# A change to a kernel

A Trainium2 kernel in raw Bass. Each change is traced through the code before it is run; then its result is given, and at the end why.

## The inputs

From the reference program:

~~~python
D_MODEL = 1024
BATCH = 1
SEQ = 512
DEPTH = 1
N_GROUPS = 4
GROUP_WIDTH = D_MODEL // N_GROUPS
HEAD_DIM = 64
GROUP_HEADS = GROUP_WIDTH // HEAD_DIM
CONV_CH = GROUP_WIDTH
CONV_WIDTH = 3
NSA_HEADS = GROUP_HEADS
CMP_LEN = 32
CMP_STRIDE = 16
SLC_LEN = 64
N_SLC = 16
WINDOW = 512
CMP_HIDDEN = GROUP_WIDTH
MLA_HEADS = GROUP_HEADS
Q_LORA = 3 * GROUP_WIDTH // 4
KV_LORA = GROUP_WIDTH // 2
NOPE_DIM = HEAD_DIM
ROPE_DIM = HEAD_DIM // 2
V_DIM = HEAD_DIM
ROPE_THETA = 10000.0
SB_HEADS = GROUP_HEADS
N_BUCKETS = 32
MAX_DISTANCE = 128
D_FF = 4 * D_MODEL
Q_BLOCK = 128
EPS = 1e-6
A_SIZES = [CONV_CH] * 3
NSA_SIZES = [NSA_HEADS * HEAD_DIM] + [HEAD_DIM] * 6 + [3 * NSA_HEADS]
MLA_SIZES = [Q_LORA, KV_LORA, ROPE_DIM]
SB_SIZES = [SB_HEADS * HEAD_DIM] * 3
IN_SIZES = A_SIZES + NSA_SIZES + MLA_SIZES + SB_SIZES
IN_COLS = sum(IN_SIZES)
f32 = jnp.float32
RET_HEADS = 4
RET_DK = 128
RET_DV = 256
RET_CHUNK = 128
GLA_HEADS = 4
GLA_DK = 128
GLA_DV = 256
GLA_RANK = 16
def setup_inputs(seed=0):
    out = dict(first_inputs(seed))
    for name, value in second_inputs(seed + 1).items():
        if name != "x":
            out[name + "_2"] = value
    return out
def setup_inputs(seed=0):
    import zlib
    import numpy as np
    out = dict(_drawn_inputs(seed))
    spreads = {}
    factors = {'conv_b': 3.803,
     'nsa_q_norm': 7.627,
     'nsa_k_norm': 7.966,
     'mla_q_a_norm': 5.567,
     'mla_kv_norm': 3.912,
     'mla_q_norm': 6.123,
     'mla_k_norm': 5.59,
     'norm2_w': 2.71,
     'ret_norm_w_2': 28.0,
     'ret_norm_b_2': 64.0,
     'gla_b_alpha_2': 13.322,
     'gla_norm_w_2': 27.656,
     'attn_sinks_2': 45.512,
     'rel_bias': 3.444,
     'out_norm_w': 3.502,
     'norm_mix_pre_2': 4.314,
     'norm_mix_post_2': 8.0,
     'norm_ffn_pre_2': 7.184,
     'norm_ffn_post_2': 8.0}
    for name, (base, spread) in spreads.items():
        noise = np.random.default_rng([zlib.crc32(name.encode()), seed]).standard_normal(out[name].shape)
        drawn = base * np.exp(spread * noise) if base else spread * noise
        out[name] = __import__('jax').numpy.asarray(drawn.astype(out[name].dtype))
    for name, factor in factors.items():
        out[name] = (out[name] * factor).astype(out[name].dtype)
    return out
~~~

## The kernel

This version passes the check below. Parts that the changes do not touch are left out, as marked.

~~~python
from contextlib import ExitStack
import numpy as np
import concourse.bass as bass
from concourse import mybir
ALU = mybir.AluOpType
ACT = mybir.ActivationFunctionType
F32 = mybir.dt.float32
F32R = mybir.dt.float32r
AX = mybir.AxisListType.X
P = 128
T = 512
N_TAB = 2 * T
# ... lines 13 to 21 left out
HD = 64
N_BUCKETS = 32
QKD = 96
F1 = 4 * D // P
PARTS1 = (6, 12, 14)
MOST1, LAST1 = max(PARTS1), len(PARTS1) - 1
F2 = 2816 // P
# ... lines 29 to 34 stand in the diff
N_ST = NT - 1
RAW = 3
N_ALONE = PARTS1[0]
SPL = 3
PCOL = {}
def _columns():
    at = 0
    for name, n in (("norm1", 8), ("conv_w", 6), ("conv_b", 2), ("nsa_q", 1), ("nsa_k", 2), ("mla_qa", 2),
# ... lines 43 to 45 left out
        PCOL[name] = at
        at += n
    return at
NPCOL = _columns()
SWA_SLOPE = np.exp2(-8.0 * np.arange(1, 17) / 16)
SWA_HEAD = [[(2 * (c // 4) + hf) * 4 + c % 4 for hf in range(2)] for c in range(8)]
IN_PARTS = ("cq", "n2", "pre", "fpre") + tuple(("ret", h) for h in range(1, 4)) + tuple(("gla", h) for h in range(4))
def plan():
# ... lines 54 to 120 left out
    part, ends = together(("kvc", "ksw"))
# ... lines 122 to 175 left out
    part, ends = together([("up1", 0, 0)])
    run([("use_h", "n2"), part(0, KD), ("norm", "n2"), ("st_norm", "n2")] + ends)
    for step in [step for step in order if step[0] == "sb_scores"]:
        at = order.index(step)
# ... lines 180 to 184 left out
    def behind(step, moved):
        for m in moved:
            order.remove(m)
        at = order.index(step) + 1
# ... lines 189 to 221 left out
    part, ends = together([("rq", 0)])
# ... lines 223 to 240 left out
    for h in range(4):
        nxt = (("gq", h + 1), ("gk", h + 1)) if h < 3 else (("gate", 1, 0), ("wq", 0))
# ... lines 243 to 251 left out
        if h < 3:
            put(("gla_scale", h + 1))
        put(("gla_out", h))
    put(("gla_split", 3))
# ... lines 256 to 262 stand in the diff
    for i in range(rounds):
        here = filler[len(filler) * i // rounds:len(filler) * (i + 1) // rounds]
        if i >= 2:
            order.append(("swa_pv",) + groups[i - 2])
        if i < len(groups):
# ... lines 268 to 283 left out
    at = order.index(("swa_turn", 7, 1)) + 1
# ... lines 285 to 297 left out
    part, end = together([("fg", 0, 2)])
# ... lines 299 to 331 left out
RING, BEHIND = {}, {}
def place_weights():
    on, at = [(0, None)] * (2 * SPL), 0
    for n, i in enumerate(SPLIT):
# ... lines 336 to 339 left out
        for m, unit in enumerate(units):
            at = (at + at % size) % (2 * SPL)
# ... lines 342 to 346 left out
            at = (at + size) % (2 * SPL)
# ... lines 348 to 356 left out
        elif not paired and RAW in free:
# ... lines 358 to 384 left out
LAST_MLA = max(n for n, step in enumerate(ORDER) if step[0] == "att_scores" and step[1][0][0] == "mla")
for n, step in enumerate(ORDER):
# ... lines 387 to 392 left out
FIRST_LOADS = 2
U_WEIGHT = {"n1": "norm1", "n2": "norm2", "pre_u": "pre", "fpre": "fpre"}
SEMAPHORES = """x_in0 x_in1 x_in2 x_in3 x_back ones_set r_cols mask_in mixer_in kv_in ksw_in kr_in kr_turn kr_again mla_w zeros table_out const_in wqb_in misc_in late_in alibi_in alibi_s bias_in y_out
w_hi wa_hi w_lo slot_used v_chain s_chain sq_s sq_v rstd rstd_used
# ... lines 397 to 403 stand in the diff
        self.at = {}
        self.n = {}
        self.sem = {}
    def did(self, name, *key, by=1):
        self.n[name] = self.n.get(name, 0) + by
        assert (name, key) not in self.at, (name, key)
        self.at[(name, key)] = self.n[name]
        return self.sem[name], by
    def after(self, name, *key):
        v = self.at.get((name, key)) or self.known.get((name, key))
# ... lines 414 to 419 left out
def _program(ctx, nc, a, known):
    C = Counts(known)
    did, after = C.did, C.after
    for name in SEMAPHORES:
        C.sem[name] = ctx.enter_context(nc.semaphore(name))
# ... lines 425 to 431 left out
    def sb(name, shape, dt=F32):
        return ctx.enter_context(nc.sbuf_tensor(name, shape, dt))
    bank = [ctx.enter_context(nc.psum_tensor(f"bank{b}", [P, 512], F32)) for b in range(8)]
    with nc.sbuf_tensor("t3_lo", [P, KD, T], F32R) as t3_lo:
        pass
    x_sb = sb("x_sb", [P, KD, T])
# ... lines 438 to 447 left out
    with nc.sbuf_tensor("sq_parts", [P, 3, T], F32R) as sq_r:
# ... lines 449 to 456 left out
    with nc.sbuf_tensor("ret_a_lo", [P, 1280], F32R) as ret_a_lo:
        pass
    with nc.sbuf_tensor("ret_a_v", [P, 1280], F32) as ret_a_v:
# ... lines 460 to 463 left out
    def sa(name, shape, dt=F32):
        return area.enter_context(nc.sbuf_tensor(name, shape, dt))
# ... lines 466 to 474 left out
    def se(name, shape, dt=F32):
        return early.enter_context(nc.sbuf_tensor(name, shape, dt))
# ... lines 477 to 486 left out
    part = ExitStack()
    def sp_(name, shape, dt=F32):
        return part.enter_context(nc.sbuf_tensor(name, shape, dt))
# ... lines 490 to 497 left out
    def sm_(name, shape, dt=F32):
        return mla_first.enter_context(nc.sbuf_tensor(name, shape, dt))
# ... lines 500 to 511 left out
    def sn(name, shape, dt=F32):
        return nsa.enter_context(nc.sbuf_tensor(name, shape, dt))
# ... lines 514 to 547 left out
    def ret_parts(what, dt):
        with ExitStack() as s:
            return [s.enter_context(nc.sbuf_tensor(n + what, [P, k, T], dt)) for n, k in (("qf_", 2), ("kf_", 2), ("vt_", NT))]
# ... lines 551 to 557 left out
    def si(name, shape, dt=F32):
        return inner.enter_context(nc.sbuf_tensor(name, shape, dt))
# ... lines 560 to 565 left out
    def sg(name, shape, dt=F32):
        return fp.enter_context(nc.sbuf_tensor(name, shape, dt))
    decay = sg("decay", [P, 4, T])
    ret_a_hi = sg("ret_a_t", [P, 1280], F32R)
    ret_o = (mix_o, att_pt)
    fp.close()
    ga_t = sg("ga_t", [P, T], F32R)
    wa_hl = sg("wa_hl", [P, T], F32R)
    gscan = sg("gscan", [P, T])
    gmask = sg("gmask", [P, P])
    gk_i = sg("gk_i", [P, T])
    g_st = sg("g_st", [P, N_ST, 256])
    g_qs = sg("g_qs", [P, T])
    ga_tok = sg("ga_tok", [P, NT, 3 * GA], F32R)
    wa2 = gk_i
    fp.close()
    g_ln, g_b, g_eb, g_ed = att_l[:, 0], att_l[:, 1], att_l[:, 2], att_l[:, 3]
    g_x = g_ln
    tiles_of = lambda t: t.rearrange("p (m i) -> p m i", i=P)
# ... lines 585 to 594 stand in the diff
    inner.close()
    m_hl = [si("m_hi", [P, KD, T], F32R), si("m_lo", [P, KD, T], F32R)]
    w_extra = si("w_extra", [P, 2, 1024], F32R)
    inner.close()
    mixers.close()
    mixers.enter_context(nc.sbuf_tensor("up to w_late", [P, KD, T], F32))
    w_late = mixers.enter_context(nc.sbuf_tensor("w_late", [P, 2, 1024], F32R))
    mixers.close()
    w_hi, w_lo = [[t[:, r] for r in range(SPL)] + [w_extra[:, n], w_fourth[:, n], w_late[:, n]] for n, t in enumerate(w_ring)]
    f_acc = merged
    N_PE = 4
    hid2 = [si("hid2_hi", [P, MOST2, T], F32R), si("hid2_lo", [P, MOST2, T], F32R)]
    sig2, sig_g = si("sig2", [P, 2, T]), si("sig_g", [P, 2, T])
    x_t = si("x_t", [P, 10, T], F32R)
    w_more2 = si("w_more2", [P, 1024])
# ... lines 610 to 613 left out
    LEFT, RIGHT = halves_t
# ... lines 615 to 627 left out
    def quarter(name, m):
        at = RING[(name, m)]
        half = slice(at % 2 * 512, at % 2 * 512 + 512)
        return w_ring[0][:, at // 2, half], w_ring[1][:, at // 2, half]
# ... lines 632 to 636 left out
    in_rows = lambda t: t.rearrange("p a (b n) -> p (a b) n", b=2)
    t_units = [in_rows(t[:, 2 * n:2 * n + 2]) for t, k in ((u2_lo05, 3), (x_t, 5)) for n in range(k)]
    t_hl = {"n2": [[in_rows(t[:, 2 * n:2 * n + 2]) for n in range(4)] for t in (h_hi, h_lo)],
            "h3": [[in_rows(m_hl[1][:, 2 * n:2 * n + 2]) for n in range(4)],
                   [in_rows(t3_lo[:, 2 * n + 2:2 * n + 4]) for n in range(3)] + [w_extra[:, 0].rearrange("p (k n) -> p k n", k=4)]],
            "fpre": [t_units[0:4], t_units[4:8]]}
# ... lines 643 to 649 stand in the diff
    last_gates = [p for p in PAIR_LIST if p[0] == "pair3"][-1]
    u2_t, q_t, p6_t = [tmp[:, n // 2, halves_t[n % 2]] for n in range(3)]
    def x_quarter(key, k, which):
        if which in (T1, T2, T3, T4):
# ... lines 654 to 664 left out
    def pair_low(n, c):
        return after("hid_d" if by_vector(n, c) else "hid_p", n, c)
# ... lines 667 to 689 left out
    def full(name):
        b, _, k = tenants[name]
        return C.sem[f"bank_full{b}"], k + 1
# ... lines 693 to 695 left out
    def release(name):
        return C.sem[f"bank_free{tenants[name][0]}"], 1
    def ps(name):
        return bank[tenants[name][0]]
# ... lines 700 to 732 left out
    EPS_COL = {"eps": 0, "eps*64": 1, "eps*96": 2, "gn_eps": 3}
# ... lines 734 to 750 left out
        if key in UNNORMED:
            return r_h[0:parts, 0:cols]
        return rstd_t[0:(P if key[0] == "mk" else parts), ring_at[key] % 3, 0:cols]
    def h_free(eng, key):
        last = None
# ... lines 756 to 762 left out
        if last in PAIR_LIST:
            eng.wait_ge(*after("st_pe", last, 6))
# ... lines 765 to 773 left out
    def att(u):
        kind = u[0]
        if kind in ("slc", "win"):
            _, h, qt = u
            pb = HD * (h % 2)
# ... lines 779 to 781 left out
            return dict(q=nq[pb:pb + HD, h // 2, qt * P:(qt + 1) * P], k=k[pb:pb + HD, 0:(qt + 1) * P],
# ... lines 783 to 786 left out
                        bank_last=(kind == "win" and h % 2 == 1 and qt == NT - 1),
                        gate=gates[:, qt, g:g + 1])
        if kind == "mla":
            _, h, qt = u
            return dict(q=mq[:, h, qt * P:(qt + 1) * P], k=mk[:, h, 0:(qt + 1) * P], w=(qt + 1) * P,
                        factor=q_factor[:, qt, h:h + 1],
                        bias=causal[:, (NT - 1 - qt) * P:T],
                        v=[mv[:, kt, h * HD:(h + 1) * HD] for kt in range(qt + 1)],
                        out=("mla_o", h // 2), pb=HD * (h % 2), qt=qt, first=True, last=True,
                        bank_first=(h % 2 == 0 and qt == 0), bank_last=(h % 2 == 1 and qt == NT - 1), gate=None)
    def ret_qk(name):
        n = name[1] % 2
        return [t[:, n] for t in ((qf_hi, qf_lo, qf_v) if name[0] == "rq" else (kf_hi, kf_lo, kf_v))]
    def qk_ready(name):
        return after("qk_lo", name) if name in FROM_U else evacuated(name)
    def ret_tile(t, jt):
        return t[:, SB_OFF[jt]:SB_OFF[jt] + T - jt * P]
# ... lines 804 to 811 stand in the diff
        return att_l[:, 2 * (g % 2) + r // 2, r % 2 * 256:r % 2 * 256 + 256]
    def swa_small(what, g):
        return swa_t[:, what, 4 * g:4 * g + 4].rearrange("p (f j) -> p f j", f=2)
    SWA_MAX, SWA_NEG, SWA_SINK, SWA_SUM, SWA_DEN, SWA_INV = range(6)
# ... lines 816 to 820 left out
    att_at = {u: i for i, u in enumerate(att_order)}
    ATT_RING = 6
    def att_row(u):
# ... lines 824 to 826 left out
        return (x_sb if u[0] == "mla" else tmp)[:, r - 4], par[:, NPCOL + 4 * (r - 4):NPCOL + 4 * (r - 4) + 4]
# ... lines 828 to 833 left out
    SB_OFF = [0, 512, 896, 1152]
# ... lines 835 to 837 left out
    def _(pe):
# ... lines 839 to 848 left out
        def fill(name, ins, keep=False):
            b = tenants[name][0]
            ins.then_inc(C.sem[f"bank_full{b}"], 1)
            n_full[b] += 1
            if not keep:
                filled.append(b)
# ... lines 855 to 860 left out
        def mm(out, lhs, rhs, start, stop, **kw):
            return pe.matmul(out, lhs, rhs, start=start, stop=stop, **kw)
# ... lines 863 to 876 left out
        def down_halves(nm, nk, i0):
# ... lines 878 to 880 left out
            def rows(hf, k0, k1):
# ... lines 882 to 905 left out
        def ms(key, n_src):
# ... lines 907 to 927 left out
            if key[0] == "mq":
                for t in range(NT):
                    last = mm(out[:, t:t + 1], rhs[:, t * P:(t + 1) * P], one[0:parts, 0:1], True, True,
                              skip_group_check=True)
                fill(("ms", key), last)
                return
            rows = P if key[0] == "mk" else parts
# ... lines 935 to 942 left out
        for step in ORDER:
            stage = step[0]
            if stage == "bias_tables":
                pe.wait_ge(C.sem["misc_in"], 16 * N_MISC)
                pe.wait_ge(*after("bcast_v"))
                for n, (c0, p0) in enumerate(TAB):
                    rows = slice(p0, p0 + N_BUCKETS + 1)
# ... lines 950 to 953 left out
            elif stage == "out_end":
# ... lines 955 to 958 left out
                outs = [take(name + (hf,))[:, 0:T // 2] for hf in range(2)]
                sums = [take(("ms", "post", hf))[:, 0:T // 2] for hf in range(2)]
                def rows(hf, k0, k1):
# ... lines 962 to 982 left out
            elif stage == "r_cols":
# ... lines 984 to 987 left out
                for t in range(NT):
                    last = mm(out[:, t:t + 1], r_h[:, t * P:(t + 1) * P], ident[:, 0:1], True, True,
                              skip_group_check=True)
# ... lines 991 to 995 left out
            elif stage == "fmk":
# ... lines 997 to 1002 left out
                if only in (["left"], ["right"]):
                    hf = only == ["right"]
                    side, tail = halves_t[hf], (0,) * (1 - hf)
                    for k in range(k0, k1):
                        wsl = slice(k * P, (k + 1) * P)
                        pe.wait_ge(*after("u_hi", seen_h, k, *tail))
                        for name in names:
                            i = SLOTS[name][0]
                            o = ps(name)[:, side]
                            mm(o, w_hi[RING[i]][:, wsl], xh[k][:, side], k == 0 and not hf, False,
                               skip_group_check=True)
# ... lines 1014 to 1170 left out
            elif stage == "cmp_turn_h":
                pe.wait_ge(*after("cmp_v", "i"))
                out = take("cmp_h")
                for kv in range(2):
                    pe.wait_ge(*evacuated(("cmp_u", kv)))
                    for c in range(2):
                        last = mm(out[:, (2 * kv + c) * 32:(2 * kv + c + 1) * 32], cmp_t[:, kv, c * P:(c + 1) * P], cmp_i[:],
                                  True, True, skip_group_check=True)
# ... lines 1179 to 1191 left out
            elif stage == "cmp_bias":
# ... lines 1193 to 1196 left out
                for qt in range(NT):
                    last = mm(out[:, qt * n:(qt + 1) * n], cb_t[:, qt * P:(qt + 1) * P], flip4, True, True,
                              skip_group_check=True)
                fill("cmp_bias", last)
            elif stage == "cmp_scores":
# ... lines 1202 to 1205 left out
                for qt in range(NT):
                    for j in range(2):
                        for hf in range(2):
                            pb = HD * hf
                            last = mm(ps(("cmp_sc", hf))[:, (qt * 2 + j) * N_CMP:(qt * 2 + j + 1) * N_CMP],
                                      nq[pb:pb + HD, j, qt * P:(qt + 1) * P], cmp_k[pb:pb + HD, 1, 0:N_CMP],
                                      True, True, skip_group_check=True)
# ... lines 1213 to 1220 left out
            elif stage == "att_scores":
# ... lines 1222 to 1229 left out
                for u in step[1]:
                    A = att(u)
                    fill(("sc", u), mm(ps(("sc", u))[:, 0:A["w"]], A["q"], A["k"], True, True))
            elif stage == "att_turn":
                for u in step[1]:
                    A = att(u)
# ... lines 1236 to 1240 left out
            elif stage == "att_pv":
# ... lines 1242 to 1245 left out
                outs = [ps(A["out"])[A["pb"]:A["pb"] + HD, A["qt"] * P:(A["qt"] + 1) * P] for _, A in units]
# ... lines 1247 to 1253 left out
                for u, A in units:
                    pe.wait_ge(*evacuated(("pt", u)))
                n = len(units[0][1]["v"])
                for b in range(n):
                    for (u, A), out in zip(units, outs):
                        last = mm(out, A["v"][b], att_pt[:, att_at[u] % 2, b * P:(b + 1) * P],
                                  A["first"] and b == 0, A["last"] and b == n - 1)
                        if b == n - 1:
                            if A["bank_last"]:
                                fill(A["out"], last)
                            else:
                                last.then_inc(*did("att_done", u))
            elif stage == "swa_scores":
                _, c, g = step
                pe.wait_ge(*evacuated(("wk", 1)))
# ... lines 1269 to 1279 stand in the diff
                for j in range(2):
                    out = take(("swa_pt", c, g, j))
                    for hf in range(2):
                        row = swa_row(c, g, hf, j)
                        for b in range(swa(c, hf, 2 * g + j)["w"] // P):
# ... lines 1285 to 1287 left out
            elif stage == "swa_pv":
# ... lines 1289 to 1292 left out
                for j in range(2):
                    pe.wait_ge(*evacuated(("swa_pt", c, g, j)))
                    qt = 2 * g + j
                    sides = [swa(c, hf, qt) for hf in range(2)]
# ... lines 1297 to 1305 left out
            elif stage == "mla_v":
                pe.wait_ge(*after("rstd_used", "ckv"))
                pe.wait_ge(C.sem["wqb_in"], 16 * N_MLA)
                for n in range(2):
                    out = take(("mv", n))
                    for t in range(2):
                        tt = 2 * n + t
                        last = mm(out[:, t * 256:(t + 1) * 256], ckv[:, tt * P:(tt + 1) * P], wvb[:], True, True,
                                  skip_group_check=True)
# ... lines 1315 to 1323 left out
            elif stage == "sb_scores":
# ... lines 1325 to 1327 left out
                for h in (2 * pair, 2 * pair + 1):
                    pb = HD * (h % 2)
# ... lines 1330 to 1332 left out
                for h in (2 * pair, 2 * pair + 1):
                    fill(("z", h, kt), mm(ps(("z", h, kt))[:, 0:P], ident_r[:], sbm_r[:, 2], False, False,
                                          skip_group_check=True), keep=True)
            elif stage == "sb_exp":
                _, pair, kt = step
                w = T - kt * P
                for h in (2 * pair, 2 * pair + 1):
                    out = take_over(("r", h, kt), ("z", h, kt))
                    for j in range(NT - 1, kt, -1):
                        for half in (sb_hi, sb_lo):
                            mm(out[:, (j - kt) * P:w], sbm_r[:, 1], half[:, h % 2, SB_OFF[j]:SB_OFF[j] + T - j * P],
                               False, False, skip_group_check=True)
                    pe.wait_ge(*after("sb_lo", h, kt))
                    for half in (sb_hi, sb_lo):
                        last = mm(out[:, 0:w], sbm_r[:, 0], half[:, h % 2, SB_OFF[kt]:SB_OFF[kt] + w], False,
                                  half is sb_lo, skip_group_check=True)
                    fill(("r", h, kt), last)
            elif stage == "sb_pv":
# ... lines 1351 to 1354 left out
                for kt in range(NT):
                    w = T - kt * P
                    for h in (2 * pair, 2 * pair + 1):
                        pb = HD * (h % 2)
# ... lines 1359 to 1361 left out
            elif stage == "ret_scores":
# ... lines 1363 to 1367 left out
                ks = slice(jt * P, (jt + 1) * P)
                fill(("rs", h, jt), mm3(out[:, 0:T - jt * P], kh[:, ks], kl[:, ks], qh[:, jt * P:T], ql[:, jt * P:T],
                                        True, True))
            elif stage == "ret_pv":
                h = step[1]
                pe.wait_ge(*evacuated((("rv", h // 2), NT - 1)))
                pe.wait_ge(*after("ra_lo", h, NT - 1))
# ... lines 1375 to 1426 left out
                        fill(("last", c), mm(ps(("last", c))[:, 0:T // 2], ident[:], f_acc[:, c, halves_t[1]], False, True))
            elif stage == "gla_chunks":
                h = step[1]
                pe.wait_ge(*evacuated(("ga_s", h)))
                for e in range(2):
                    out = take(("gla_o", h, e))
                    for m in range(NT):
# ... lines 1434 to 1436 left out
                        if m:
                            pe.wait_ge(*evacuated(("kv", h, m - 1)))
                            last = mm(out[:, ms_], g_st[:, m - 1, e * P:(e + 1) * P], g_qs[:, ms_], False, True,
                                      skip_group_check=True)
                    fill(("gla_o", h, e), last)
    @block.scalar
    def _(act):
# ... lines 1444 to 1452 left out
        act.activation(w_hi[0][:, 512:1024], w_raw[:, 0, 512:1024], ACT.Copy).then_inc(*did("first_hi"))
# ... lines 1454 to 1458 left out
        def copy_out(name, dst, src_ap, scale=1.0):
            act.wait_ge(*full(name))
            act.activation(dst, src_ap, ACT.Copy, scale=scale).then_inc(*release(name))
# ... lines 1462 to 1471 left out
        def square(key, c):
            srcs, parts, cols, one, scale, eps, waits = norms[key]
# ... lines 1474 to 1490 left out
        def last_half_square(hf):
# ... lines 1492 to 1494 left out
            act.activation(f_acc[:, KD - 1, halves_t[hf]], ps(last_f + (hf,))[:, 0:T // 2], ACT.Copy).then_inc(*did("last_c", hf))
# ... lines 1496 to 1504 left out
        def post_rstd(hf):
            r_half = rstd("post")[:, halves_t[hf]]
            act.wait_ge(*full(("ms", "post", hf)))
            act.activation(r_half, ps(("ms", "post", hf))[:, 0:T // 2], ACT.Ln, scale=norms["post"][4],
                           bias=small[:, EPS_COL["eps"], 6:7]).then_inc(*release(("ms", "post", hf)))
            act.wait_ge(*evacuated(("ms", "post", hf)))
            act.activation(r_half, r_half, ACT.Exp, scale=-0.5).then_inc(*did("rstd", "post", hf))
        def norm(key):
            srcs, parts, cols, one, scale, eps, waits = norms[key]
# ... lines 1514 to 1522 left out
            if key == "fpost":
                act.wait_ge(*after("rstd_used", ring_order[ring_at[key] - 3]))
                for hf in range(2):
# ... lines 1526 to 1528 left out
                    act.activation(r_half, total, ACT.Ln, scale=scale,
                                   bias=small[:, EPS_COL[eps], 6:7]).then_inc(*did("last_r", hf))
                    act.wait_ge(*after("last_r", hf))
                    act.activation(total, r_half, ACT.Exp, scale=-0.5).then_inc(*did("rstd", key, hf))
# ... lines 1533 to 1536 left out
            if key[0] == "mq":
                factor = q_factor[:, :, key[1]]
                act.activation(factor, ps(("ms", key))[:, 0:NT], ACT.Ln, scale=scale,
                               bias=small[:, EPS_COL[eps], 6:7]).then_inc(*release(("ms", key)))
                act.wait_ge(*evacuated(("ms", key)))
                act.activation(factor, factor, ACT.Exp, scale=-0.5).then_inc(*did("rstd", key))
                return
            rows = P if key[0] == "mk" else parts
# ... lines 1545 to 1550 left out
            act.activation(rstd(key), ps(("ms", key))[0:rows, 0:cols], ACT.Ln, scale=scale,
                           bias=small[0:rows, e, 6:7]).then_inc(*release(("ms", key)))
            act.wait_ge(*evacuated(("ms", key)))
            act.activation(rstd(key), rstd(key), ACT.Exp, scale=-0.5).then_inc(*did("rstd", key))
        def ready(name, c=None):
# ... lines 1556 to 1562 stand in the diff
            act.wait_ge(*after("st_s", name, {1: 2, 2: 4, 3: 3, 4: 4}[s]))
            act.wait_ge(*slot_done[BEHIND[(name, m)]])
            act.activation(quarter(name, m)[0], s_of(name, s), ACT.Copy).then_inc(*did("st_hi", name, m))
        def raw_hi(name, m):
            b = SLOTS[name][0]
# ... lines 1568 to 1570 left out
            act.activation(quarter(name, m)[0], raw(i)[:, c0:c0 + 512], ACT.Copy).then_inc(*did("wq_hi", name, m))
        def slots_hi(*slots):
            for i in slots:
                act.wait_ge(*landed(i))
                act.wait_ge(*slot_done[BEHIND[i]])
                act.activation(w_hi[RING[i]], raw(i), ACT.Copy).then_inc(*did("wa_hi", i))
        def pair_c11(name):
            r1_free(act, name, 0)
            act.wait_ge(*after("st_pe", name, Q_W12))
            act.activation(r1[:, 0, LEFT], ps((name, "a"))[:, 0:T // 2], ACT.Relu).then_inc(*release((name, "a")))
        def pair_left(name):
# ... lines 1582 to 1585 left out
            act.activation(hid1[0][:, name[2]], r1[:, 0], ACT.Copy).then_inc(*did("hid_s", ("up1", name[1], name[2])))
# ... lines 1587 to 1592 left out
        def pair_p6(name):
            old = pair_before(name)
            if old is not None:
                act.wait_ge(*after("st_u2", old))
            act.wait_ge(*after("st_pe", name, Q_S2))
            act.activation(p6_t, ps((name, "b"))[:, 0:T // 2], ACT.Copy).then_inc(*release((name, "b")))
        def gate_left(name):
            gate_free(act, name)
            act.wait_ge(*after("st_pe", name, Q_W12))
            act.activation(gate_rows(name)[1][:, LEFT], ps((name, "a"))[:, 0:T // 2], ACT.Sigmoid).then_inc(*did("sg", name, 0))
        def gate_right(name):
            g, s, u = gate_rows(name)
            act.wait_ge(*evacuated((name, "c")))
            act.activation(s[:, RIGHT], g[:, RIGHT], ACT.Sigmoid).then_inc(*did("sg", name, 1))
        def gate_high(name):
            act.wait_ge(*after("prod2", name))
            act.activation(hid2[0][:, name[2]], gate_rows(name)[0], ACT.Copy).then_inc(*did("hid_s2", name))
        def last_gate(name):
            act.wait_ge(*after("prod_d2", name, "gate"))
            act.activation(pair_half(name, "c"), gate_rows(name)[0][:, RIGHT], ACT.Sigmoid).then_inc(*did("sg", name, 1))
            for b, side in (("c", RIGHT), ("d", LEFT)):
                act.wait_ge(*after("prod_d2", name, b))
                act.activation(hid2[0][:, name[2], side], pair_half(name, b), ACT.Copy).then_inc(*did("hid_s2", name, b))
        def gates_left(name):
            act.wait_ge(*after("o_ready", 2, KD - 1))
            act.wait_ge(*after("st_pe", name, Q_W12))
            act.activation(gate3[:, name[2], LEFT], ps((name, "a"))[:, 0:T // 2], ACT.Sigmoid).then_inc(*release((name, "a")))
        def gates_right(name):
            act.wait_ge(*evacuated((name, "c")))
            g = gate3[:, name[2], RIGHT]
            act.activation(g, g, ACT.Sigmoid).then_inc(*did("sg", name, 0))
        def gates_second(name):
            act.wait_ge(*evacuated((name, "d")))
            g = gate3[:, name[2] + 1]
            act.activation(g, g, ACT.Sigmoid).then_inc(*did("sg", name, 1))
        def gates_phase(pairs):
# ... lines 1629 to 1647 left out
            act.wait_ge(*after("st_pe", pairs[-1], Q_W22))
            act.dma_start(x_sb[:, 2:KD], a["park"][:, 2:KD]).then_inc(C.sem["x_park"], 16)
            gates_second(pairs[-1])
        def pair_phase(pairs):
# ... lines 1652 to 1654 left out
            up = pairs[0][0] == "pair"
# ... lines 1656 to 1690 left out
        for step in ORDER:
            stage = step[0]
            if stage == "st_norm":
# ... lines 1694 to 1696 left out
                act.activation(r_bank[key][0][:], r_h[:], ACT.Copy).then_inc(*did("st_r", key))
            elif stage == "t3_split":
                act.wait_ge(*after("swa_n", 7, 1))
                for t in (T2, T1, T3, T4):
                    act.wait_ge(*after("st_t", "h3", t))
                    act.activation(t_hl["h3"][0][t], t_sum["h3"][t], ACT.Copy).then_inc(*did("st_xhi", "h3", ("t", t)))
            elif stage in ("st_split", "st_all"):
                key = step[1]
                for t in (T1, T2, T3, T4):
                    if stage == "st_all":
                        slots_hi(*{T1: ACT_HI[0:1], T3: ACT_HI[1:2]}.get(t, ()))
                    act.wait_ge(*after("st_t", key, t))
                    act.activation(t_hl[key][0][t], t_sum[key][t], ACT.Copy).then_inc(*did("st_xhi", key, ("t", t)))
                if stage == "st_all":
                    slots_hi(ACT_HI[2])
            elif stage == "st_x":
# ... lines 1713 to 1715 left out
                for n, (c0, side) in enumerate((X11, X21, X22)):
                    act.activation(x_hi[:, c0:c0 + 4, side], h_norm[key][:, c0:c0 + 4, side], ACT.Copy)\
                       .then_inc(*did("st_xhi", key, n))
# ... lines 1719 to 1729 left out
            elif stage == "sq_parts":
                key = step[1]
                act.wait_ge(*after("sq_v", key, len(norms[key][0]) - 1))
                act.activation(sum_high(key), sq_sum[:], ACT.Copy).then_inc(*did("sq_hi", key))
# ... lines 1734 to 1737 left out
            elif stage == "apply_h":
                for c in range(KD):
                    act.wait_ge(*(after("rstd_used", step[1]) if c == KD - 1 else after("h_t", step[1], c)))
                    act.activation(h_hi[:, c], tmp[:, c % 2], ACT.Copy).then_inc(*did("h_hi", step[1], c))
# ... lines 1742 to 1763 left out
            elif stage == "fm":
                name = step[1]
                key = name[0] if isinstance(name, tuple) else name
                if key == "up1":
# ... lines 1768 to 1771 left out
                    act.activation(hid1[0][:, c], r1[:, n % 2], ACT.Copy).then_inc(*did("hid_s", name))
                elif name in FROM_U:
                    hi, lo, v = ret_qk(name)
                    act.wait_ge(*evacuated(name))
                    act.activation(hi, v, ACT.Copy).then_inc(*did("qk_hi", name))
                elif key in ("rq", "rk"):
# ... lines 1778 to 1780 left out
                    act.activation(ret_qk(name)[0], ps(name)[:], ACT.Copy).then_inc(*did("qk_hi", name))
# ... lines 1782 to 1786 left out
                elif key == "gk":
                    copy_out(name, kf[:, name[1] % 2], ps(name)[:])
# ... lines 1789 to 1798 left out
                    n = sig_at[name]
                    act.wait_ge(*full(name))
                    act.wait_ge(*evacuated(sig_user(n - 2)))
                    functions("sigmoid")
                    act.activation(sig[:, n % 2], ps(name)[:], ACT.Sigmoid).then_inc(*release(name))
# ... lines 1804 to 1810 stand in the diff
                    act.dma_start(kv_raw[0:HD, 1], att_l[HD:P, 0]).then_inc(C.sem["kv_in"], 16)
# ... lines 1812 to 1819 stand in the diff
                    if n >= 2:
                        act.wait_ge(*evacuated(("fu", 0, n - 2)))
                    functions("sigmoid")
                    act.activation(sig_g[:, n % 2], sig2[:, n % 2], ACT.Sigmoid).then_inc(*did("gate_s", name))
            elif stage == "tm":
                _, _, name, _, s, ns = step
                if s < ns - 1:
                    continue
                if name[0] == "rv":
                    act.wait_ge(*full((("down1", LAST1, KD - 1), ("ret_o", 1, 1))[name[1]]))
                    for t in range(NT):
                        act.wait_ge(*after("rv_m", name, t))
                        for g in range(2):
                            gs = slice(g * 256, (g + 1) * 256)
                            ins = act.activation(vt_hi[:, t, gs], ps((name, t))[:, gs], ACT.Identity, bias=v_mean[:, t, g:g + 1])
                        ins.then_inc(*did("rv_hi", name, t))
# ... lines 1836 to 1838 left out
                for t in range(NT):
# ... lines 1840 to 1843 left out
                    elif name == "wv":
                        if t == 0:
                            act.wait_ge(C.sem["x_park"], 16 * N_PARK)
# ... lines 1847 to 1849 left out
                        act.activation(wv[:, t], ps((name, t))[:, 0:256], ACT.Copy).then_inc(*did("ga_hi", t))
                    else:
                        copy_out((name, t), vt[:, t], ps((name, t))[:])
                if name == "v1":
                    act.wait_ge(*evacuated(("v1", NT - 1)))
                    act.activation(gates, v1[:, :, 384:396], ACT.Exp, scale=-1.0).then_inc(*did("cmp_s", "g"))
# ... lines 1856 to 1879 left out
            elif stage == "cmp_turn":
# ... lines 1881 to 1884 left out
                act.activation(sbm_r[:], sbm[:], ACT.Copy).then_inc(*did("sb_r"))
            elif stage == "att_scores":
                functions("exp_ln")
                for u in step[1]:
                    A = att(u)
# ... lines 1890 to 1897 left out
                    else:
                        act.activation(L, L, ACT.Exp, bias=sm[:, 1:2], accum_out=sm[:, 2:3]).then_inc(*did("att_exp", u))
            elif stage == "att_turn":
                for u in step[1]:
                    A = att(u)
# ... lines 1903 to 1909 left out
            elif stage == "att_pv":
                for u in step[1]:
                    A = att(u)
# ... lines 1913 to 1915 left out
            elif stage == "swa_scores":
                _, c, g = step
                if (c, g) == (0, 0):
                    act.wait_ge(C.sem["alibi_in"], 16)
# ... lines 1920 to 2029 left out
                    act.activation(x_sb[:, c, halves_t[1]], ps(("last", c))[:, 0:T // 2], ACT.Copy).then_inc(*did("last_x", c))
# ... lines 2031 to 2042 left out
    def _(dve):
        def chain(ins):
            ins.then_inc(C.sem["v_chain"], 1)
            C.n["v_chain"] = C.n.get("v_chain", 0) + 1
            dve.wait_ge(C.sem["v_chain"], C.n["v_chain"])
        def own(name, *key):
            dve.wait_ge(*after(name, *key))
        def split(t, hi, lo, *event):
            chain(dve.tensor_copy(hi, t))
            dve.tensor_tensor(lo, t, hi.bitcast(F32), ALU.subtract).then_inc(*did(*event))
            own(*event)
# ... lines 2054 to 2067 left out
        def scaled(key, dst, src, w, parts=P):
# ... lines 2069 to 2111 left out
            dve.tensor_tensor(lo, s_of(name, s), hi.bitcast(F32), ALU.subtract).then_inc(*did("st_lo", name, m))
# ... lines 2113 to 2132 left out
        def pair_c12(name, last=False):
# ... lines 2134 to 2178 left out
                    dve.wait_ge(C.sem["x_park"], 16 * N_PARK)
                chain(dve.tensor_tensor(to, a_hi, b_hi, ALU.subtract))
                chain(dve.tensor_tensor(to, to, a_lo, ALU.add))
                dve.tensor_tensor(to, to, b_lo, ALU.subtract).then_inc(*did("st_t", "h3", t))
# ... lines 2183 to 2185 left out
                chain(dve.tensor_tensor(to, a_hi, t_sum["h3"][first], ALU.subtract))
                dve.tensor_tensor(to, to, a_lo, ALU.add).then_inc(*did("st_t", "h3", t))
        def pair_phase(pairs):
# ... lines 2189 to 2227 left out
            for b, side in (("c", RIGHT), ("d", LEFT)):
                own("prod_d2", last, b)
                own("hid_s2", last, b)
                hi, lo = [h[:, last[2], side] for h in hid2]
# ... lines 2232 to 2239 left out
            dve.tensor_tensor(t_sum[key][t], a, b, ALU.subtract).then_inc(*did("st_t", key, t))
        def t_low(key, t):
            own("st_xhi", key, ("t", t))
            hi, lo = t_hl[key][0][t], t_hl[key][1][t]
            dve.tensor_tensor(lo, t_sum[key][t], hi.bitcast(F32), ALU.subtract).then_inc(*did("st_xlo", key, ("t", t)))
# ... lines 2245 to 2270 left out
        for step in ORDER:
# ... lines 2272 to 2299 left out
            elif stage == "t3_split":
                for t in (T2, T1, T3, T4):
                    own("st_xhi", "h3", ("t", t))
                    dve.tensor_tensor(t_hl["h3"][1][t], t_sum["h3"][t], t_hl["h3"][0][t].bitcast(F32), ALU.subtract)\
                       .then_inc(*did("st_xlo", "h3", ("t", t)))
# ... lines 2305 to 2333 left out
            elif stage == "u_half":
# ... lines 2335 to 2339 left out
                dve.scalar_tensor_tensor(out=u_of[key][1][c][:, side], in0=norms[key][0][c][:, side],
                                         scalar=col(U_WEIGHT[key], c), in1=u_of[key][0][c].bitcast(F32)[:, side],
                                         op0=ALU.mult, op1=ALU.subtract).then_inc(*did("h_ready", key, c, *tail))
# ... lines 2343 to 2381 left out
            elif stage == "fm":
# ... lines 2383 to 2404 left out
                    dve.wait_ge(*evacuated(name))
                elif name == "cqr":
                    dve.wait_ge(*full(name))
                    own("zeros")
# ... lines 2409 to 2414 stand in the diff
                    v = conv_t[:, 0, 2:2 + T]
                    if key == "ac":
                        if c == 0:
                            chain(dve.memset(conv_t, 0.0))
# ... lines 2419 to 2426 left out
                elif name in FROM_U:
                    dve.wait_ge(*full(name))
                    hi, lo, v = ret_qk(name)
# ... lines 2430 to 2432 left out
                    dve.tensor_tensor(lo, v, hi.bitcast(F32), ALU.subtract).then_inc(*did("qk_lo", name))
                elif key in ("rq", "rk"):
                    hi, lo, v = ret_qk(name)
                    own("qk_hi", name)
                    dve.tensor_tensor(lo, ps(name)[:], hi.bitcast(F32), ALU.subtract).then_inc(*release(name))
                elif key == "wout":
# ... lines 2439 to 2442 left out
                    dve.tensor_tensor(x_sb[:, c], ps(name)[:], x_sb[:, c], ALU.add).then_inc(*release(name))
# ... lines 2444 to 2459 left out
                elif key == "br":
                    _, b, m = name
                    dve.wait_ge(*full(name))
                    if b == 2 and m >= G_ALONE:
                        pair, e = ("pair3", 0, m - m % 2), m % 2
                        dve.wait_ge(*after("sg", pair, e))
# ... lines 2466 to 2503 left out
            elif stage == "tm" and step[2][0] == "rv":
# ... lines 2505 to 2515 left out
                for t in range(NT):
# ... lines 2517 to 2519 left out
                    dve.tensor_scalar(v_mean[:, t], v_mean[:, t], -1 / 256, None, ALU.mult).then_inc(*did("rv_m", name, t))
# ... lines 2521 to 2530 left out
            elif stage == "ga_turn":
                own("wa_hi2")
                rows = slice(2 * GA, 3 * GA)
                dve.tensor_tensor(wa_hl[rows], wa2[rows], wa_hl[rows].bitcast(F32), ALU.subtract).then_inc(*did("wa_lo"))
# ... lines 2535 to 2686 left out
                                                       ps(("swa_sc", c, g, hf))[:, 256 * j:256 * j + A["w"]], A["bias"],
# ... lines 2688 to 2774 left out
                                      ret_tile(ret_a_hi, j).bitcast(F32), ALU.subtract).then_inc(*did("ra_lo", h, j))
# ... lines 2776 to 2882 left out
                    dve.wait_ge(C.sem["x_park"], 16 * (N_PARK + 2))
# ... lines 2884 to 2944 left out
            pool.tensor_tensor(g[:, RIGHT], g[:, RIGHT], s[:, RIGHT], ALU.mult).then_inc(*did("g_right", name))
# ... lines 2946 to 2948 left out
            pool.tensor_tensor(g, g, u, ALU.mult).then_inc(*did("prod2", name))
# ... lines 2950 to 3017 left out
        for hf, chunks in enumerate((range(KD - 2), range(N_PE, KD - 1))):
# ... lines 3019 to 3172 left out
    at = np.concatenate([[0], np.cumsum(sizes)])
    ab, ac, au, nq, kc, vc, ks, vs, kw, vw, ng, cq, ckv, kr, sq, sk, sv = [
        w1[:, at[i]:at[i + 1]] for i in range(len(sizes))]
# ... lines 3176 to 3198 left out
    at = np.concatenate([[0], np.cumsum(sizes)])
# ... lines 3200 to 3247 left out
    parts = [cols(v["norm1_w"][0]),
             np.concatenate([cols(v["conv_w"][0, k]) for k in range(3)], 1), cols(v["conv_b"][0]),
             twice(v["nsa_q_norm"][0]), twice(v["nsa_k_norm"][0, 0]),
             v["nsa_k_norm"][0, 1:3].reshape(P, 1),
             cols(v["mla_q_a_norm"][0]), cols(v["mla_kv_norm"][0]), stacked(v["mla_q_norm"][0]),
             stacked(v["mla_k_norm"][0]), cols(v["out_norm_w"][0]), cols(v["norm2_w"][0]),
# ... lines 3254 to 3258 left out
    return np.ascontiguousarray(np.concatenate(parts, axis=1).astype(f))
# ... lines 3260 to 3294 left out
~~~

## The check

Each version is built for the chip and then run in the instruction-level simulator with its race detector on. The run must end, and the outputs must be finite and agree with the reference within bounds. A version can fail by a data race, a semaphore race, a deadlock, NaN or inf, wrong values, a read of memory that it has not written, or a refusal by the build. The simulator fills memory that was never written with NaN and refuses most reads of bytes that still belong to an earlier tile. The race detector takes semaphore waits and drains, with what follows from them, as order. Queue order serves between TensorE's matmuls and transposes, except in the row-tile case below; on another engine it does not order a compute instruction's write after an earlier compute instruction's read, whatever the distance. It also counts as data races, when nothing orders them, two engines on one PSUM bank and 32-partition quadrant, reads included; two matmuls from different row tiles of one tiling mode into one bank and quadrant; and two Pool instructions in which different Q7 cores both read or both write the same 16 partitions, the cores being counted from each operand's start partition. A wait on an engine's compute instruction covers its earlier compute instructions. Most reads of SBUF or PSUM bytes last written under another tensor's name are refused, padding included.

## Change 1, to the kernel above

~~~diff
--- before.py
+++ after.py
@@ -29,6 +29,7 @@
 PARTS2 = (7, 8, 7)
 MOST2, LAST2 = max(PARTS2), len(PARTS2) - 1
 GC = 64
+SWA_RING = 2
 G_ALONE = 2
 T1, T2, T3, T4 = range(4)
 GA = 16
@@ -256,7 +257,7 @@
     filler = branch(1, whole=quarters)[4:]
     run([F(("wk", c)) for c in range(2)] + filler[:4])
     del filler[:4]
-    for c, at in ((1, 0), (2, 3), (3, 5), (4, 8), (5, 10), (6, 13), (7, 15)):
+    for c, at in ((1, 0), (2, 2), (3, 4), (4, 7), (5, 9), (6, 11), (7, 14)):
         filler[4 * at:4 * at] = quarters(("wq", c))
     groups = [(c, g) for c in range(8) for g in range(2)]
     rounds = len(groups) + 2
@@ -397,7 +398,7 @@
 h_t h_hi hy_hi u_hi h_ready bcast_v gate_v sq_hi sq_lo cmpx cmp_s cmp_v att_n att_exp att_p att_done
 mla_k mla_q sb_sp sb_r sb_lo sb_exp conv_y p_conv hid_s hid x_ready ret_done
 o_ready o_hi m_ready gla_v gla_s gla_done gla_t gate_s swa_neg swa_m swa_n swa_s swa_p swa_done table last_t last_x last_sum last_f last_r last_c last_l last_y first_hi first_lo
-st_h st_t st_xhi st_xlo st_s st_hi st_lo st_pe st_u2 st_q st_c22 hid_p hid_d st_r wq_hi sg prod2 prod_d2 g_right hid_s2 hid_p2 x_park ga_hi wa_hi2 wa_lo qk_hi qk_lo rv_hi rv_m ra_hi ra_lo""".split()
+st_h st_t st_xhi st_xlo st_s st_hi st_lo st_pe st_u2 st_q st_c22 hid_p hid_d st_r wq_hi sg prod2 prod_d2 g_right hid_s2 hid_p2 x_park swq_hi ga_hi wa_hi2 wa_lo qk_hi qk_lo rv_hi rv_m ra_hi ra_lo""".split()
 class Counts:
     def __init__(self, known):
         self.known = known
@@ -585,10 +586,18 @@
     gk_t = att_pt[:, 0].rearrange("p (m k) -> p m k", m=NT)
     ga_m = att_pt[:, 1].rearrange("p (m i) -> p m i", m=NT)
     inner.close()
+    with nc.sbuf_tensor("wq_hi", [P, 8, T], F32R) as wq_hi:
+        pass
     wq = si("wq", [P, 8, T])
-    wk = si("wk", [P, 2, T])
+    wk_hi = si("wk_hi", [P, 2, T], F32R)
     wv = x_sb[:, 0:2].rearrange("p a (t c) -> p (a t) c", c=256)
-    alibi = si("alibi", [P, 16, 256])
+    alibi = si("alibi", [P, 2 * SWA_RING, 256])
+    alibi_one = si("alibi_one", [P, 256])
+    wk_lo = si("wk_lo", [P, 2, T], F32R)
+    si("up to wq_lo", [P, 768])
+    with nc.sbuf_tensor("t4_sum", [P, 4, 256], F32) as t4_sum:
+        pass
+    wq_lo = si("wq_lo", [P, SWA_RING, T], F32R)
     w_more3 = si("w_more3", [P, 1024])
     swa_t = r_h[:, 0:64].rearrange("p (a b) -> p a b", a=8)
     swa_o = wq
@@ -643,7 +652,7 @@
     h_norm = {"n2": x_norm, "fpre": merged}
     t_sum = {"n2": [in_rows(x_sums[:, 2 * n:2 * n + 2]) for n in range(4)]}
     t_sum["fpre"] = [in_rows(sig[:]), w_more2[:].rearrange("p (k n) -> p k n", k=4)] * 2
-    t_sum["h3"] = [in_rows(x_sb[:, 2 * n + 2:2 * n + 4]) for n in range(3)] + [alibi[:, 12:16]]
+    t_sum["h3"] = [in_rows(x_sb[:, 2 * n + 2:2 * n + 4]) for n in range(3)] + [t4_sum[:]]
     KEY_OF = {"pair": "n2", "pair3": "h3", "pair2": "fpre"}
     u_of["h3"] = lin_src["h"]
     gate3 = swa_o
@@ -804,8 +813,11 @@
     def swa(c, hf, qt):
         pb, lo = HD * hf, max(0, qt - 1)
         kv = 2 * (c // 4) + hf
-        return dict(q=wq[pb:pb + HD, c, qt * P:(qt + 1) * P], k=wk[pb:pb + HD, c // 4, lo * P:(qt + 1) * P],
-                    w=(qt + 1 - lo) * P, bias=alibi[:, 2 * c + hf, (0 if qt else P):2 * P],
+        rows, qs, ks = slice(pb, pb + HD), slice(qt * P, (qt + 1) * P), slice(lo * P, (qt + 1) * P)
+        qh, ql = wq_hi[rows, c, qs], wq_lo[rows, c % SWA_RING, qs]
+        kh, kl = wk_hi[rows, c // 4, ks], wk_lo[rows, c // 4, ks]
+        return dict(parts=((qh, kh), (qh, kl), (ql, kh)),
+                    w=(qt + 1 - lo) * P, bias=alibi[:, 2 * (c % SWA_RING) + hf, (0 if qt else P):2 * P],
                     v=[wv[:, kt, kv * HD:(kv + 1) * HD] for kt in range(lo, qt + 1)], pb=pb)
     def swa_row(c, g, hf, j):
         r = 2 * hf + j
@@ -1269,11 +1281,13 @@
                 pe.wait_ge(*evacuated(("wq", c)))
                 outs = [take(("swa_sc", c, g, hf)) for hf in range(2)]
                 for j in range(2):
-                    for hf in range(2):
-                        A = swa(c, hf, 2 * g + j)
-                        last = mm(outs[hf][:, 256 * j:256 * j + A["w"]], A["q"], A["k"], True, True, skip_group_check=True)
-                        if j == 1:
-                            fill(("swa_sc", c, g, hf), last)
+                    sides = [swa(c, hf, 2 * g + j) for hf in range(2)]
+                    for part in range(3):
+                        for hf, A in enumerate(sides):
+                            last = mm(outs[hf][:, 256 * j:256 * j + A["w"]], *A["parts"][part], part == 0, part == 2,
+                                      skip_group_check=True)
+                            if (j, part) == (1, 2):
+                                fill(("swa_sc", c, g, hf), last)
             elif stage == "swa_turn":
                 _, c, g = step
                 pe.wait_ge(*after("swa_p", c, g))
@@ -1556,7 +1570,7 @@
             act.wait_ge(*after(name, c))
         def distance_bias(c):
             for k in (2 * c, 2 * c + 1):
-                act.activation(alibi[:, k], alibi[:, 15], ACT.Copy, scale=float(SWA_SLOPE[SWA_HEAD[c][k % 2]]))\
+                act.activation(alibi[:, k % (2 * SWA_RING)], alibi_one[:], ACT.Copy, scale=float(SWA_SLOPE[SWA_HEAD[c][k % 2]]))\
                    .then_inc(*did("alibi_s", k))
         def sum_hi(name, s):
             m = Q_OF_S[s]
@@ -1804,7 +1818,8 @@
                 elif key == "wq":
                     if name[1] == 0:
                         act.wait_ge(*full(("gla_o", 3, 1)))
-                    copy_out(name, wq[:, name[1]], ps(name)[:], scale=HD ** -0.5)
+                    act.wait_ge(*full(name))
+                    act.activation(wq_hi[:, name[1]], ps(name)[:], ACT.Copy, scale=HD ** -0.5).then_inc(*did("swq_hi", name))
                 elif name == "kvc":
                     act.wait_ge(*evacuated(name))
                     act.dma_start(kv_raw[HD:P, 0, 0:T - 1], kv_raw[0:HD, 0, 1:T]).then_inc(C.sem["kv_in"], 16)
@@ -1812,8 +1827,9 @@
                 elif key == "wk":
                     if name[1] == 0:
                         act.wait_ge(*after("o_ready", 1, KD - 1))
-                        act.dma_start(alibi[:, 15], a["alibi"]).then_inc(C.sem["alibi_in"], 16)
-                    copy_out(name, wk[:, name[1]], ps(name)[:])
+                        act.dma_start(alibi_one[:], a["alibi"]).then_inc(C.sem["alibi_in"], 16)
+                    act.wait_ge(*full(name))
+                    act.activation(wk_hi[:, name[1]], ps(name)[:], ACT.Copy).then_inc(*did("swq_hi", name))
                 elif key == "fg":
                     n = name[2]
                     act.wait_ge(*evacuated(name))
@@ -2409,6 +2425,18 @@
                     dve.tensor_tensor(cq[0:HD, 1], ps(name)[0:HD, :], r_h[0:HD], ALU.mult)
                     dve.tensor_tensor(kr[HD:QKD, 0], ps(name)[HD:QKD, :], r_h[HD:QKD], ALU.mult).then_inc(*release(name))
                     dve.wait_ge(*evacuated(name))
+                elif key in ("wq", "wk"):
+                    c = name[1]
+                    own("swq_hi", name)
+                    if key == "wk":
+                        dve.tensor_tensor(wk_lo[:, c], ps(name)[:], wk_hi[:, c].bitcast(F32), ALU.subtract)\
+                           .then_inc(*release(name))
+                        continue
+                    if c >= SWA_RING:
+                        dve.wait_ge(*full(("swa_sc", c - SWA_RING, 1, 1)))
+                    dve.scalar_tensor_tensor(out=wq_lo[:, c % SWA_RING], in0=ps(name)[:], scalar=HD ** -0.5,
+                                             in1=wq_hi[:, c].bitcast(F32), op0=ALU.mult, op1=ALU.subtract)\
+                       .then_inc(*release(name))
                 elif key in ("ac", "au", "ab"):
                     c = name[1]
                     dve.wait_ge(*full(name))
~~~

### Trace

1. Hunks in order.
- `SWA_RING = 2` is new.
- The insertion points of `("wq", c)` in `filler` move earlier for c ≥ 2.
- The semaphore `swq_hi` is added.
- The inner area is laid out anew: `wq_hi` over `wq`, then `wk_hi`, a four-slot `alibi`, `alibi_one`, `wk_lo`, a pad, `t4_sum` over `wq_lo`, then `w_more3`.
- `t_sum["h3"]` takes `t4_sum`.
- `swa()` returns three operand pairs and a ring bias.
- The PE score loop makes three passes.
- `distance_bias` writes slot `k % 4`.
- ScalarE writes the high parts of `wq` and `wk`. VectorE writes the low parts and now frees the banks.

2. Space. Before: 16 KiB (`wq`) + 4 (`wk`) + 16 (`alibi`) = 36 KiB, then `w_more3`. After: 16 + 4 (`wk_hi`) + 4 (`alibi`, 4 x 256 x 4 B) + 1 (`alibi_one`) + 4 (`wk_lo`) + 3 (768 x 4 B) = 32 KiB, and `wq_lo` 4 KiB ends at 36 KiB. `w_more3` keeps its offset and the total does not grow. `t4_sum` lies at 32..36 KiB, exactly where `alibi[:, 12:16]` lay.

3. Ring of `wq_lo`: can the new VectorE wait deadlock? It waits for `full(("swa_sc", c - SWA_RING, 1, 1))`, which is filled in round 2(c-2)+1 = 2c-3. The length of `branch(1)` is left out. Taking 16 units of 4 quarters gives 64 - 4 - 4 + 28 = 84 filler entries over 18 rounds, with boundaries 0, 4, 9, 14, 18, 23, 28, 32, 37, 42, 46, 51, 56, 60. The last quarter of c=2 is entry 11, round 2, against a needed round 1. For c=4 it is entry 31, round 6, against 5. For c=7 it is entry 59, round 12, against 11. The scores of c are read in round 2c: 4, 8 and 14. Each write stands after the round it waits for and before the round that uses it. Under that length there is no cycle. The new points look chosen for this window.

4. Is the wait sufficient? The last reader of slot c % 2 is the (g=1, j=1, part=2, hf=1) matmul, and that is the one filling `("swa_sc", c-2, 1, 1)`. The hf=0 matmuls are issued before it, and matmuls complete in program order, so all reads are covered.

5. PE passes. For each j the parts run 0, 1, 2 with `start` at part 0 and `stop` at part 2. In one bank the j=0 group is complete before j=1 starts and clears the written bits, so no open group loses its sum; the PSUM page of the Trainium skill makes exactly that the hazard. The finished j=0 data stays, because a start clears bits and not data. The two hf sides are row tiles 0..63 and 64..127 and go to different `outs[hf]`, so no two row tiles meet in one bank provided the tenants differ in bank, as both are taken together. `fill` fires once for each hf, at (1, 2). Writing `(qh,kh)+(qh,kl)+(ql,kh)` is the usual three-term product.

6. Evacuation of `wq` and `wk`. ScalarE waits `full(name)`, writes `wq_hi` with scale 0.125 and increments `swq_hi`. VectorE runs `own("swq_hi", name)`, then computes ps x 0.125 - `wq_hi` and increments the release. The two PSUM readers are ordered, so there is no bank collision. One PSUM and one SBUF input is legal for VectorE. The PE wait `evacuated(("wq", c))` now follows VectorE, which follows ScalarE, so both parts have landed. `evacuated(("wk", 1))` covers `wk` 0, since VectorE freed that earlier. The `did` keys are distinct because the name is the key.

7. Names. `wq_hi` is written by ScalarE and read by PE and VectorE under that name. `swa_o = wq` lies on the same bytes. Its writer must follow the scores of chunk c, the same relation as before, because the pv rounds come two rounds after the scores. The new VectorE read of `wq_hi[:, c]` precedes its release, which PE awaits before those scores. `swa_o` is read under `wq` after being written there.

8. Bias ring: is slot `k % 4` overwritten while VectorE reads the bias of c-2? The call sites of `distance_bias` are left out. It takes one c, so per-chunk calls are likely. If ScalarE calls it in the score step of c or c-1, its exponentials of (c-2, 1) already waited for VectorE's result. All chunks at the start would break the ring, but no printed line shows that. The source `alibi_one` is separate and is filled by the DMA under `alibi_in`, awaited at (0, 0).

9. Reuse after the attention. `m_hl[1]` covers 16..32 KiB of the area: `wk_hi`, `alibi`, `alibi_one`, `wk_lo` and the pad. `t3_split` on ScalarE waits `swa_n` (7, 1), which follows VectorE's wait for the full scores and hence the last PE read of `wk_lo`. The `t4_sum` write is VectorE's own. It formerly had to follow the biases of c=6 and 7, now the PE reads of `wq_lo`; those end before the (7, 1) scores are full, which VectorE awaited to read them.

10. First use of `wq_lo[:, 0]`. `("wq", 0)` belongs to the h=3 list of the gated stage, before `wk` 0, whose `o_ready` 1 wait guards the area behind `wq`. VectorE's write at 32..34 KiB follows `swq_hi`, hence ScalarE's wait for `gla_o` (3, 1). The lines that set the offsets of the tenants of those bytes before that are left out. That they are clear by then is not proven.

11. Does VectorE now block at `("wq", 0)`? It waits for ScalarE, which waits for `gla_o` (3, 1) full. Should that step stand before VectorE's `kv` work for h=3, a cycle would arise. ScalarE already blocked there and has its own work in that stage, which suggests that the step stands after the chunks; the placement lines are left out.

12. `wk_lo` is written after `swq_hi` of `wk`, which follows the `o_ready` wait, so its old tenants are as clear as those of `wk_hi`. The subtraction inputs are high parts viewed as F32, a plain 4-byte read.

13. Weighing. No printed line shows a fault. The riskiest new access is VectorE's early write of `wq_lo[:, 0]`, closed as far as printed by `own("swq_hi", name)` behind `full(("gla_o", 3, 1))`. Next come the bias ring, and a possible hang at `("wq", 0)`. The forecast is a pass, with a race on the early write as the main alternative.

Verdict before the run: it passes the check (chance of passing: 73 in 100).

### Result

The version passed the check. It also gave the right result on a Trainium2 chip.

## Why change 1 passed

A near version failed with a data race:

~~~text
RaceCondition: Single-core race (core 0)
WRITE(m_lo) without proper synchronization with prior op WRITE(alibi) which is DVE instruction #1209, but this WRITE is only synchronized with DVE instructions through #1207.
Prior Instruction I-16475 : DVE TensorTensor wait:S[v_chain]>=156 out=[dt.float32@alibi_set:[[1024, 128], [1, 1024]]] in=[dt.float32@alibi_set:[[1024, 128], [1, 1024]], dt.float32@h_lo_set+2048:[[4096, 128], [512, 4], [1, 256]]] op=AluOpType.add  update:S[st_t]++1
[cut]
~~~

From that version to this one:

~~~diff
--- before.py
+++ after.py
@@ -594,5 +594,9 @@
     alibi = si("alibi", [P, 2 * SWA_RING, 256])
     alibi_one = si("alibi_one", [P, 256])
-    wk_lo, wq_lo = si("wk_lo", [P, 2, T], F32R), si("wq_lo", [P, SWA_RING, T], F32R)
+    wk_lo = si("wk_lo", [P, 2, T], F32R)
+    si("up to wq_lo", [P, 768])
+    with nc.sbuf_tensor("t4_sum", [P, 4, 256], F32) as t4_sum:
+        pass
+    wq_lo = si("wq_lo", [P, SWA_RING, T], F32R)
     w_more3 = si("w_more3", [P, 1024])
     swa_t = r_h[:, 0:64].rearrange("p (a b) -> p a b", a=8)
@@ -649,5 +653,5 @@
     t_sum = {"n2": [in_rows(x_sums[:, 2 * n:2 * n + 2]) for n in range(4)]}
     t_sum["fpre"] = [in_rows(sig[:]), w_more2[:].rearrange("p (k n) -> p k n", k=4)] * 2
-    t_sum["h3"] = [in_rows(x_sb[:, 2 * n + 2:2 * n + 4]) for n in range(3)] + [alibi[:, 0:4]]
+    t_sum["h3"] = [in_rows(x_sb[:, 2 * n + 2:2 * n + 4]) for n in range(3)] + [t4_sum[:]]
     KEY_OF = {"pair": "n2", "pair3": "h3", "pair2": "fpre"}
     u_of["h3"] = lin_src["h"]
~~~

The place that could most easily break is the fourth h3 sum. `t3_split` on ScalarE goes through `(T2, T1, T3, T4)` and writes `t_hl["h3"][0][t]`, slices of `m_hl[1]`, which is `m_lo` at 16 to 32 KiB of the inner area. Before each slice it waits only for `after("st_t", "h3", t)`. T2's slice is `m_lo[:, 2:4]`, 20 to 24 KiB.

In the near version `alibi` had shrunk to 4 KiB at 20 to 24 KiB, and `alibi[:, 0:4]` held T4's sum. The message fits: VectorE instruction #1209 is an add into `alibi` that increments `st_t`, and the write of `m_lo` was ordered only through #1207. The second instruction is not printed; it is likely ScalarE's T2 split. T2's is the only one of the four slices that meets `alibi`, and it is written before the split reads T4's sum, so it could put high parts over a sum still to be read.

Here `wk_hi`, `alibi`, `alibi_one`, `wk_lo` and the pad take 4 + 4 + 1 + 4 + 3 KiB after `wq`, so `t4_sum` covers 32 to 36 KiB, past `m_lo`. Besides `wq_lo`, whose last reads are over by then, the only tensor printed there that the split touches is `w_extra[:, 0]`, T4's low part, which VectorE writes in place after `own("st_xhi", "h3", ("t", t))`. The passing kernel had `alibi[:, 12:16]` on those bytes. The rule, that a wait for one tile's sum does not order a later one's, comes from code and message.

The trace in hindsight. The forecast was right. Steps 2 and 9 hold the deciding layout: `t4_sum` at 32 to 36 KiB, `m_hl[1]` at 16 to 32 KiB. Neither asks whether ScalarE's per-tile writes of `m_lo` could meet T4's sum, so the risk that the near version shows was laid out but not named. Step 3 rested on an assumed filler length, step 8 on unseen calls of `distance_bias`, and steps 10 and 11 on unseen offsets and placement. For these inputs the run settles those doubts in the checker: no hang at `("wq", 0)`, no race on the bias ring or on the early write of `wq_lo[:, 0]`. The chip run shows a right result, not the absence of races.

To carry over. When a buffer that also lends bytes to a later phase shrinks or moves, recompute the byte range of each borrowed slice against everything that phase writes, and check that each writer comes after the last read of the bytes it covers, not only after its own tile's sum. In the near version a wait for T4's sum alone would not have been enough, since the split reads that sum only after it has written T2's slice.
